# A change to a kernel

A Trainium2 kernel in raw Bass. Each change is traced through the code before it is run; then its result is given, and at the end why.

## The inputs

From the reference program:

~~~python
D_MODEL = 1024
BATCH = 1
SEQ = 512
DEPTH = 1
N_BRANCH = 4
BR_WIDTH = 512
CONV_K = 4
NORM_EPS = 1e-6
GDN_HEADS = 4
GDN_DK = 128
GDN_DV = 128
GDN_CHUNK = 64
GLA_HEADS = 4
GLA_DK = 64
GLA_DV = 128
GLA_LOWRANK = 16
GLA_GATE_NORMALIZER = 16.0
GLA_CHUNK = 64
SSD_HEADS = 8
SSD_HEADDIM = 64
SSD_STATE = 128
SSD_GROUPS = 2
SSD_CHUNK = 64
NSA_HEADS = 8
NSA_KV_HEADS = 2
NSA_HEADDIM = 64
CMP_BLOCK = 32
CMP_STRIDE = 16
SEL_BLOCK = 64
SEL_TOPK = 16
WINDOW = 512
NSA_QBLOCK = 64
FORCED_SCORE = 1e4
GDN_QK = GDN_HEADS * GDN_DK
GDN_V = GDN_HEADS * GDN_DV
GLA_K = GLA_HEADS * GLA_DK
GLA_V = GLA_HEADS * GLA_DV
SSD_INNER = SSD_HEADS * SSD_HEADDIM
SSD_BC = SSD_GROUPS * SSD_STATE
NSA_Q = NSA_HEADS * NSA_HEADDIM
NSA_KV = NSA_KV_HEADS * NSA_HEADDIM
D_IN = sum(w for _, w in IN_SPLITS)
F32 = jnp.float32
_first_inputs = first_inputs
_narrow_inputs = first_inputs
N_MEM = 256
ATTN_HEADS = 8
ATTN_HEAD_DIM = D_MODEL // 16
RET_HEADS = 4
RET_QK_DIM = D_MODEL // 16
def setup_inputs(seed=0):
    out = dict(first_inputs(seed))
    for name, value in second_inputs(seed + 1).items():
        if name != "x":
            out[name + "_2"] = value
    return out
def setup_inputs(seed=0):
    import zlib
    import numpy as np
    out = dict(_drawn_inputs(seed))
    spreads = {}
    factors = {'mem_2': 6.192,
     'norm_mix_w_2': 8.0,
     'attn_q_norm_w_2': 8.0,
     'attn_k_norm_w_2': 8.0,
     'ret_decay_f_2': 47.648,
     'ret_decay_b_2': 47.968,
     'ret_gn_w_2': 8.0,
     'norm_mem_w_2': 8.0,
     'norm_memkv_w_2': 8.0,
     'w_mq_2': 7.453,
     'w_mkv_2': 5.737,
     'mem_q_norm_w_2': 8.0,
     'mem_k_norm_w_2': 8.0,
     'w_mo_2': 5.932,
     'norm_moe_w_2': 8.0,
     'w_group_2': 3.023,
     'w_router_2': 2.929,
     'w_exp_gate_2': 2.768}
    for name, (base, spread) in spreads.items():
        noise = np.random.default_rng([zlib.crc32(name.encode()), seed]).standard_normal(out[name].shape)
        drawn = base * np.exp(spread * noise) if base else spread * noise
        out[name] = jnp.asarray(drawn.astype(out[name].dtype))
    for name, factor in factors.items():
        out[name] = (out[name] * factor).astype(out[name].dtype)
    return out
~~~

## The kernel

This version passes the check below. Parts that the changes do not touch are left out, as marked.

~~~python
import math
from contextlib import ExitStack
import numpy as np
import concourse.bass as bass
from concourse import mybir
F32 = mybir.dt.float32
I32 = mybir.dt.int32
U32 = mybir.dt.uint32
ALU = mybir.AluOpType
ACT = mybir.ActivationFunctionType
AX = mybir.AxisListType
P = 128
D = 1024
KD = D // P
SEQ = 512
NT = SEQ // P
# ... lines 17 to 34 left out
N_EXPERTS = 32
N_GROUPS = 4
FF = 512
SLOTS = 64
N_OVER = -(-((2 * SEQ - N_EXPERTS) // SLOTS) // 2) * 2
N_BLOCKS = N_EXPERTS + N_OVER
N_CMP = 31
SLOPES = [2.0 ** (-8.0 * (h + 1) / ALIBI_HEADS) for h in range(ALIBI_HEADS)]
BAND = SEQ + (NT - 1) * P
def shape_constants():
# ... lines 45 to 58 left out
    same = (p // 64) == (c // 64)
# ... lines 60 to 70 left out
    count = (a <= 64) * 1.0 + ((a % 4 == 0) & (a <= 256)) + (a % 16 == 0)
    t["mix_dist"] = -a
    t["mix_log"] = np.where(count > 0, np.log(np.maximum(count, 1)), MASKED)
    t["ahead"] = np.maximum(-dist, 0)
    t["ahead"] = np.maximum((band - (NT - 1) * P) - p, 0)
# ... lines 76 to 82 left out
    at = 0
    cols = []
    for k, v in t.items():
# ... lines 86 to 88 left out
        cols.append(v)
# ... lines 90 to 92 left out
        self.sem, self.n, self.base = sem, 0, 0
    def up(self, by=1):
        self.n += by
        return self.sem, by
    def at(self, k):
        return self.sem, self.base + k
    def now(self):
        return self.sem, self.n
class Core:
# ... lines 102 to 110 stand in the diff
        self.achain = n("scalar_step")
        self.gchain = n("gpsimd_step")
        self.ready = n("product_ready")
# ... lines 114 to 126 stand in the diff
    def ps(self, stack, name, shape=(P, SEQ), dt=F32):
# ... lines 128 to 134 stand in the diff
        at, n = self.const_at[name]
        return self.ins["shape_constants"][:, at:at + n]
def linker(eng, sig):
    def link(ins):
        ins.then_inc(*sig.up())
        eng.wait_ge(*sig.now())
        return ins
    return link
class Stream:
    def __init__(self, core, stack, slots, items):
# ... lines 145 to 151 stand in the diff
        _, _, a, b = self.items[n]
        return self.ring[:, n % self.slots, 0:a * b].rearrange("p (a b) -> p a b", a=a)
    def load(self, sp):
        n = self.issued
        key, src, _, _ = self.items[n]
        sp.dma_start(self.view(key), src).then_inc(*self.landed[n % self.slots].up(16))
        self.issued += 1
    def arrived(self, eng, key):
        n = self.at[key]
        eng.wait_ge(self.landed[n % self.slots].sem, 16 * (n // self.slots + 1))
    def refill(self, sp, key, wait=None):
        assert self.at[key] + self.slots == self.issued or self.issued >= len(self.items), key
        if self.issued < len(self.items):
            if wait:
                sp.wait_ge(*wait)
            self.load(sp)
def product_block(core, jobs, stream=None, loads=(), banks=6):
    nc = core.nc
    st = ExitStack()
    bank = [core.ps(st, f"bank{b}") for b in range(banks)]
# ... lines 172 to 174 left out
    for job in jobs:
        seen[job[2]] += 1
        nth.append(seen[job[2]])
    last_of = {}
    for j, job in enumerate(jobs):
        if job[0] is not None:
            last_of[job[0]] = j
    with core.block() as block:
        @block.sync
        def _(sp):
            for dst, src in loads:
                sp.dma_start(dst, src).then_inc(*core.dma.up(16))
            for key in sorted(last_of, key=lambda k: last_of[k]):
                stream.refill(sp, key, core.ready.at(last_of[key] + 1))
# ... lines 189 to 200 left out
        def reader(eng, which, chain):
            link = linker(eng, chain)
            if loads:
                eng.wait_ge(*core.dma.at(16 * len(loads)))
            for j, (_, _, e, read) in enumerate(jobs):
                if e == which:
                    eng.wait_ge(*core.ready.at(j + 1))
                    read(link, bank[j % banks]).then_inc(*free[which].up())
        @block.vector
        def _(dve):
            reader(dve, "v", core.vchain)
        @block.scalar
        def _(act):
            reader(act, "a", core.achain)
    st.close()
def sum_of(nc, out, pairs):
    for n, (lhsT, rhs) in enumerate(pairs):
        last = nc.tensor.matmul(out, lhsT, rhs, start=(n == 0), stop=(n == len(pairs) - 1))
    return last
def copy_on(nc, which, out, in_):
    return nc.vector.tensor_copy(out, in_) if which == "v" else nc.scalar.copy(out, in_)
def transpose_job(core, srcs, dst, which, gain=None, item=None):
# ... lines 223 to 225 left out
    def fill(bank):
        for i, s in enumerate(srcs):
            last = nc.tensor.transpose(bank[0:n, i * m:(i + 1) * m], s, core.ident[0:m, 0:m])
# ... lines 229 to 239 left out
def channel_major(core, stream, src, item, cols, m, ntok=SEQ, kd=KD):
# ... lines 241 to 245 left out
def token_major(core, stream, src, item, tile, cols, n, kd=KD):
# ... lines 247 to 251 left out
def rms_rows(core, src, tiles, dst):
# ... lines 253 to 259 left out
    with core.block() as block:
        @block.scalar
        def _(act):
            link = linker(act, core.achain)
            for t in range(tiles):
                link(nc.scalar.activation(sq[:], src[:, t, :], ACT.Square, accum_out=ss[:, t:t + 1]))
            nc.scalar.activation(rs[:], ss[:], ACT.Sqrt, scale=1.0 / D, bias=core.eps[:, 0:1]).then_inc(*rooted.up())
# ... lines 267 to 274 left out
def norm_to_channels(core, src, tiles, gain, hT, keep=None):
    st = ExitStack()
    xn = keep if keep is not None else core.sb(st, "normed", [P, tiles, D])
# ... lines 278 to 283 left out
def norm_channels(core, chunks, group, eps, gains, per_head, ntok=SEQ, mean=True):
# ... lines 285 to 291 left out
    bank = [core.ps(st, f"sums{b}") for b in range(2)]
# ... lines 293 to 337 left out
    bank = [core.ps(st, f"raw{b}") for b in range(4)]
# ... lines 339 to 344 left out
        def _(sp):
            for key in sorted(last_of, key=lambda k: last_of[k]):
                stream.refill(sp, key, core.ready.at(last_of[key] + 1))
# ... lines 348 to 371 left out
        def _(act):
            for j, (_, _, dst, w) in enumerate(chunks):
                act.wait_ge(*convolved.at(j + 1))
                nc.scalar.activation(dst, acc[:, j % 3, :], ACT.Silu,
                                     bias=bias[:, w:w + 1] if bias is not None else 0.0).then_inc(*activated.up())
    st.close()
def merge_branch(core, stream, hT, yT, n, merged):
# ... lines 379 to 382 left out
    gate = core.sb(st, "gate", [P, 3, SEQ])
    part = core.sb(st, "part", [P, 3, SEQ])
    gated, multiplied, added = core.sig("gate_ready"), core.sig("branch_gated"), core.sig("branch_added")
    jobs = [(half, t) for half in range(2) for t in range(NT)]
    w_br = stream.view(f"w_br{n}")
    with core.block() as block:
        @block.sync
        def _(sp):
            stream.refill(sp, f"merge{n}_0", core.ready.at(NT))
            stream.refill(sp, f"merge{n}_1", core.ready.at(2 * NT))
            stream.refill(sp, f"w_br{n}", None)
        @block.tensor
        def _(pe):
            stream.arrived(pe, f"w_br{n}")
            for j, (half, t) in enumerate(jobs):
                stream.arrived(pe, f"merge{n}_{half}")
                if j >= 3:
                    pe.wait_ge(*gated.at(j - 2))
# ... lines 401 to 405 left out
        def _(act):
            for j in range(len(jobs)):
# ... lines 408 to 410 left out
                nc.scalar.activation(gate[:, j % 3, :], gate_bank[j % 3][:], ACT.Sigmoid).then_inc(*gated.up())
        @block.vector
        def _(dve):
            for j, (half, t) in enumerate(jobs):
                dve.wait_ge(*gated.at(j + 1))
# ... lines 416 to 427 left out
def gate_with_z(core, stream, hT, item, y, out=None):
    nc = core.nc
    st = ExitStack()
    bank = [core.ps(st, f"z{b}") for b in range(4)]
    z = core.sb(st, "z", [P, 2, SEQ])
    gated, used = core.sig("z_ready"), core.sig("z_used")
    with core.block() as block:
        @block.sync
        def _(sp):
            stream.refill(sp, item, core.ready.at(NT))
        @block.tensor
        def _(pe):
            stream.arrived(pe, item)
            for t in range(NT):
                token_major(core, stream, hT, item, t, 0, SEQ)(bank[t]).then_inc(*core.ready.up())
        @block.scalar
        def _(act):
            for t in range(NT):
# ... lines 446 to 448 left out
                nc.scalar.activation(z[:, t % 2, :], bank[t][:], ACT.Silu).then_inc(*gated.up())
        @block.vector
        def _(dve):
            for t in range(NT):
                dve.wait_ge(*gated.at(t + 1))
                nc.vector.tensor_tensor(y[:, t, :], y[:, t, :], z[:, t % 2, :], ALU.mult).then_inc(*used.up())
# ... lines 455 to 489 left out
        def fill(bank, t=t):
# ... lines 491 to 528 left out
    bank = core.ps(st, "sums")
# ... lines 530 to 534 left out
        def _(pe):
            nc.tensor.matmul(bank[:, 0:n], upto, rate[:].rearrange("p t h -> p (t h)"), start=True, stop=True)
            nc.tensor.matmul(bank[:, n:2 * n], core.ones, rate[:].rearrange("p t h -> p (t h)"), start=True, stop=True
                             ).then_inc(*summed.up())
# ... lines 539 to 546 left out
        def _(act):
            act.wait_ge(*split.at(1))
            nc.scalar.activation(e_rest[:], tot[:], ACT.Exp)
            nc.scalar.activation(e_cum[:], cum[:], ACT.Exp)
            nc.scalar.activation(e_total[:].rearrange("p t h -> p (t h)"), bank[:, n:2 * n], ACT.Exp)
    st.close()
def gdn(core, stream, hT, dec, y):
# ... lines 554 to 561 left out
    inner = ExitStack()
# ... lines 563 to 566 left out
        def _(sp):
            sp.dma_start(taps[:], ins["conv_a"]).then_inc(*core.dma.up(16))
            sp.wait_ge(*core.dma.at(16))
# ... lines 570 to 581 left out
    inner = ExitStack()
    rows = [core.ps(inner, f"rows{b}") for b in range(2)]
# ... lines 584 to 595 left out
        def _(sp):
            sp.dma_start(strict[:], core.const("strict_bias")).then_inc(*core.dma.up(16))
            sp.dma_start(causal[:], core.const("causal_biasT")).then_inc(*core.dma.up(16))
# ... lines 599 to 649 left out
    inner = ExitStack()
# ... lines 651 to 656 left out
    first = [core.ps(psum_in, f"first{b}") for b in range(2)]
# ... lines 658 to 665 left out
        def _(sp):
            for lvl in range(7):
                sp.dma_start(level[:, lvl, :], core.const(f"level{lvl}")).then_inc(*core.dma.up(16))
            sp.wait_ge(*core.dma.at(16 * 7))
        @block.vector
        def _(dve):
            for t in range(NT):
                nc.vector.tensor_copy(four(inv[:, t, :]), core.ident.unsqueeze(1).to_broadcast([P, H, P]))
                nc.vector.tensor_copy(four(invT[:, t, :]), core.ident.unsqueeze(1).to_broadcast([P, H, P]))
# ... lines 675 to 736 left out
    scaled, solved, kept = core.sig("kv_scaled"), core.sig("kv_solved"), core.sig("kv_kept")
# ... lines 738 to 761 left out
        def _(act):
            for t in range(NT):
                act.wait_ge(*solved.at(t + 1))
                nc.scalar.copy(u[:, t, :], u_bank[t % 2][:])
                nc.scalar.copy(wT[:, t, :], w_bank[t % 2][:]).then_inc(*kept.up())
# ... lines 767 to 771 left out
    y_bank = [core.ps(psum_in, f"y{b}") for b in range(2)]
    s_bank = core.ps(psum_in, "ds")
# ... lines 774 to 810 left out
        def _(act):
            for t in range(NT):
                act.wait_ge(*stepped.at(t + 1))
                nc.scalar.copy(y[:, t, :], y_bank[t % 2][:]).then_inc(*written.up())
# ... lines 815 to 817 left out
def gla(core, stream, hT, gkT, y):
    nc, ins = core.nc, core.ins
    st = ExitStack()
    H, DK, DV = 4, 64, 128
# ... lines 822 to 831 left out
        def read(link, bank, t=t):
# ... lines 833 to 839 left out
        jobs.append((None, lambda bank, t=t: nc.tensor.matmul(bank[:, 0:256], gkT[:, t * P:(t + 1) * P], w_gk[:],
                                                              start=True, stop=True), "v",
                     lambda link, bank, t=t: nc.vector.tensor_tensor(gk[:, t, :], bank[:, 0:256], b_gk[:], ALU.add)))
    product_block(core, jobs, stream, loads=[(w_gk[:], ins["w_gk"][0]), (b_gk[:], ins["b_gk"].to_broadcast([P, 256]))]
                  + [(mats[:, i, :], core.const(x)) for i, x in enumerate(names)])
    inner = ExitStack()
# ... lines 846 to 849 left out
        def _(dve):
            link = linker(dve, core.vchain)
            dve.wait_ge(*logged.at(1))
            link(nc.vector.scalar_tensor_tensor(out=gk[:], in0=gk[:], scalar=0.0, in1=mag[:], op0=ALU.min, op1=ALU.subtract))
            nc.vector.tensor_scalar(gk[:], gk[:], 1.0 / 16.0, None, ALU.mult)
        @block.scalar
        def _(act):
            link = linker(act, core.achain)
            link(nc.scalar.activation(mag[:], gk[:], ACT.Abs))
            link(nc.scalar.activation(mag[:], mag[:], ACT.Exp, scale=-1.0))
            nc.scalar.activation(mag[:], mag[:], ACT.Ln, bias=core.one[:, 0:1]).then_inc(*logged.up())
    inner.close()
    inner = ExitStack()
# ... lines 863 to 880 left out
        def _(act):
            act.wait_ge(*summed.at(1))
            nc.scalar.activation(dec[:], tot[0:DK, 0:NT * H], ACT.Exp)
        @block.vector
        def _(dve):
            nc.vector.memset(state[:], 0.0)
    sums = [core.ps(inner, f"sums{b}") for b in range(3)]
# ... lines 888 to 914 left out
        near, far, y_bank, s_bank = (core.ps(psum_in, x) for x in ("near", "far", "y", "ds"))
# ... lines 916 to 951 left out
            def _(act):
                act.wait_ge(*stepped.at(1))
                nc.scalar.copy(y[:, t, :], y_bank[:])
# ... lines 955 to 957 left out
def ssd(core, stream, hT, dec, y):
    nc, ins = core.nc, core.ins
    st = ExitStack()
    H, HD = 8, 64
# ... lines 962 to 966 left out
    inner = ExitStack()
    xT = core.sb(inner, "xT", [P, 4, SEQ])
# ... lines 969 to 972 left out
        def _(sp):
            sp.dma_start(taps[:], ins["conv_c"]).then_inc(*core.dma.up(16))
            sp.dma_start(bias[:], ins["conv_bias_c"]).then_inc(*core.dma.up(16))
            sp.dma_start(skip[:], ins["d_skip_c"].to_broadcast([P, H])).then_inc(*core.dma.up(16))
            sp.wait_ge(*core.dma.at(48))
# ... lines 978 to 983 left out
    inner = ExitStack()
# ... lines 985 to 990 left out
    rows = [core.ps(inner, f"rows{b}") for b in range(2)]
# ... lines 992 to 994 left out
    per = lambda ap: ap.rearrange("p (h c) -> p h c", h=H)
# ... lines 996 to 999 left out
        def _(sp):
            sp.dma_start(causal[:], core.const("causal_biasT")).then_inc(*core.dma.up(16))
# ... lines 1002 to 1070 left out
        def _(act):
            for t in range(NT):
                act.wait_ge(*spread.at(t + 1))
                nc.scalar.activation(decay[:, t % 2], decay[:, t % 2], ACT.Exp).then_inc(*exped.up())
    inner.close()
    st.close()
def attention(core, jobs, tables=()):
# ... lines 1078 to 1090 left out
    scored, maxed, exped, transposed, turned, mixed, written, tabled = (core.sig(x) for x in names)
# ... lines 1092 to 1154 left out
                    link(nc.vector.tensor_scalar(inv[:, i:i + 1], inv[:, i:i + 1], job["gate"], None, ALU.mult))
# ... lines 1156 to 1193 left out
    at = (NT - 1 - tile) * P
    return table[:, at:at + n]
def nsa(core, stream, hT, gates, y):
    nc, ins = core.nc, core.ins
    st = ExitStack()
    HD = 64
# ... lines 1200 to 1206 left out
    inner = ExitStack()
# ... lines 1208 to 1237 left out
        jobs.append((None, lambda bank, c=c: sum_of(nc, bank[0:HD, 0:1], [(w1[c][:, l, :], pos[c][:, l:l + 1]) for l in range(32)]),
                     "a", lambda link, bank, i=i: nc.scalar.copy(pb[:, i:i + 1], bank[0:HD, 0:1])))
    for i, c in enumerate(("k", "v")):
        def fill(bank, c=c):
# ... lines 1242 to 1244 left out
        def read(link, bank, i=i, c=c):
# ... lines 1246 to 1251 left out
    product_block(core, jobs, loads=loads)
# ... lines 1253 to 1261 left out
    inner = ExitStack()
# ... lines 1263 to 1268 left out
        def _(sp):
            sp.dma_start(dist[:], core.const("causal_dist")).then_inc(*core.dma.up(16))
            sp.dma_start(cdist[:], core.const("cmp_dist")).then_inc(*core.dma.up(16))
            sp.wait_ge(*core.dma.at(32))
    jobs, tables = [], []
    for h in range(8):
        g, lo = h // 4, (h // 4) * HD
        rows = slice(lo, lo + HD)
# ... lines 1277 to 1280 left out
        for t in range(NT):
# ... lines 1282 to 1285 left out
            for b, (kT, vv) in enumerate(((ksT, vs), (kwT, vw))):
                n = (t + 1) * P
                jobs.append(dict(q=q, k=[kT[rows, 0:n]], n=n, bias=band_of(table[:, h % 2, :], t, n),
                                 v=[(P, vv[:, c, rows]) for c in range(t + 1)], dv=HD, out=out,
                                 gate=gates[:, t, 3 * h + 1 + b:3 * h + 2 + b], add=True, table=h))
# ... lines 1291 to 1296 left out
    for half, item in enumerate(items):
# ... lines 1298 to 1312 left out
        def _(dve):
            link = linker(dve, core.vchain)
            for t in range(NT):
                link(nc.vector.tensor_tensor(out[:, t, :], out[:, t, :], gain, ALU.mult))
                nc.vector.tensor_tensor(x[:, t, :], x[:, t, :], out[:, t, :], ALU.add)
def mixer(core, stream, hT, y):
    nc, ins = core.nc, core.ins
    st = ExitStack()
    HD = 64
# ... lines 1322 to 1334 left out
    product_block(core, jobs, stream, loads=[(half_ones[:], core.const("half_ones")), (gq[:], ins["mix_qk_gain"])])
    with core.block() as block:
        @block.vector
        def _(dve):
            nc.vector.tensor_scalar(gq[:, 0:1], gq[:, 0:1], HD ** -0.5, None, ALU.mult)
    norm_channels(core, [[qT[:, c, :]] for c in range(4)] + [[kT[:, c, :]] for c in range(4)], half_ones[:],
                  core.eps[:, 0:1], [gq[:, 0:1]] * 4 + [gq[:, 1:2]] * 4, HD)
    inner = ExitStack()
# ... lines 1343 to 1347 left out
        def _(sp):
            sp.dma_start(dist[:], core.const("mix_dist")).then_inc(*core.dma.up(16))
            sp.dma_start(logs[:], core.const("mix_log")).then_inc(*core.dma.up(16))
            sp.wait_ge(*core.dma.at(32))
    jobs, tables = [], []
    for h in range(8):
        lo = (h % 2) * HD
        rows = slice(lo, lo + HD)
# ... lines 1356 to 1371 left out
    ahead = core.sb(st, "ahead", [P, BAND])
# ... lines 1373 to 1385 left out
    product_block(core, jobs, stream, loads=[
        (lg[:, 0:4], ins["ret_decay_f_2"].to_broadcast([P, 4])), (lg[:, 4:8], ins["ret_decay_b_2"].to_broadcast([P, 4])),
        (ahead[:], core.const("ahead")), (behind[:], core.const("behind")), (gn[:], ins["ret_gn_w_2"].to_broadcast([P, SEQ]))])
# ... lines 1389 to 1408 left out
    inner = ExitStack()
    s_bank = [core.ps(inner, f"scores{b}") for b in range(4)]
    y_bank = [core.ps(inner, f"y{b}") for b in range(NT)]
    sT = core.sb(inner, "scoresT", [P, 2, NT, SEQ])
    scored, decayed, mixed, written = core.sig("ret_scored"), core.sig("ret_decayed"), core.sig("ret_mixed"), core.sig("ret_written")
    with core.block() as block:
# ... lines 1415 to 1446 left out
        def _(act):
            for j in range(H * NT):
                h, i = j // NT, j % NT
                act.wait_ge(*mixed.at(j + 1))
                nc.scalar.copy(y[:, i, SEQ + h * P:SEQ + (h + 1) * P], y_bank[i][:, 0:P]).then_inc(*written.up())
# ... lines 1452 to 1463 left out
    saved, core.eps = core.eps, core.gn_eps
    head_rms(core, ret, H, P, gn[:].rearrange("p (h w) -> p h w", h=H))
    core.eps = saved
    gate_with_z(core, stream, hT, "mix_rg", ret)
    st.close()
def cross_attention(core, stream, hT, memT, yT_or_y):
# ... lines 1470 to 1472 left out
    H, HD = 4, 256
# ... lines 1474 to 1479 left out
    for half in range(2):
# ... lines 1481 to 1483 left out
    for half in range(2):
# ... lines 1485 to 1487 left out
    for half in range(2):
        for t in range(2):
            jobs.append((f"mem_v{half}", token_major(core, stream, memT, f"mem_v{half}", t, 0, SEQ), "va"[t % 2],
                         lambda link, bank, half=half, t=t: copy_on(nc, "va"[t % 2], v[:, t, half * SEQ:(half + 1) * SEQ], bank[:])))
    product_block(core, jobs, stream, loads=[(g[:], ins["mem_qk_gain"])])
    with core.block() as block:
        @block.vector
        def _(dve):
            nc.vector.memset(zero[:], 0.0)
            nc.vector.tensor_scalar(g[:, 0:2], g[:, 0:2], HD ** -0.5, None, ALU.mult)
# ... lines 1498 to 1509 left out
def route(core, hT, w_route, slots, gates, over_expert, n_over):
    nc = core.nc
    st = ExitStack()
    sb = lambda n, s, dt=F32: core.sb(st, n, s, dt)
# ... lines 1514 to 1519 left out
    pick = [sb(f"pick{c}", [P, NT, N_EXPERTS]) for c in range(2)]
    both = sb("both", [P, NT, N_EXPERTS])
    jobs = []
    for t in range(NT):
        def fill(bank, t=t):
            return sum_of(nc, bank[:, 0:36], [(hT[:, k, t * P:(t + 1) * P], w_route[:, k, :]) for k in range(KD)])
        def read(link, bank, t=t):
# ... lines 1527 to 1530 left out
    product_block(core, jobs, loads=[(iota[:], core.const("iota")), (below[:], core.const("below"))])
    bc = lambda ap, n: ap.unsqueeze(2).to_broadcast([P, NT, n])
    row = lambda a, n: iota[:, a:a + n].unsqueeze(1).to_broadcast([P, NT, n])
# ... lines 1534 to 1568 left out
        def _(act):
            act.wait_ge(*chosen.at(1))
            nc.scalar.activation(diff[:], diff[:], ACT.Exp)
            nc.scalar.activation(gexp[:], gexp[:], ACT.Exp).then_inc(*exped.up())
    rank_bank, cnt_bank, base_bank = (core.ps(st, n) for n in ("ranks", "counts", "bases"))
    rank, cnt = sb("rank", [P, NT, N_EXPERTS]), sb("cnt", [N_EXPERTS, 1])
    more, over, incl = sb("more", [N_EXPERTS, 8]), sb("over", [N_EXPERTS, 1]), sb("incl", [N_EXPERTS, 1])
    past = sb("past", [N_EXPERTS, N_OVER])
    first, later = sb("first", [P, N_EXPERTS]), sb("later", [P, N_EXPERTS])
# ... lines 1578 to 1582 left out
    with core.block() as block:
        @block.tensor
        def _(pe):
# ... lines 1586 to 1588 left out
            sum_of(nc, cnt_bank[0:E, 0:1], [(both[:, t, :], core.ones[:, 0:1]) for t in range(NT)]).then_inc(*ranked.up())
            pe.wait_ge(*counted.at(1))
            nc.tensor.matmul(base_bank[:, 0:E], over[:, 0:1].to_broadcast([E, P]), below[0:E, 0:E], start=True, stop=True)
            nc.tensor.matmul(base_bank[0:E, E:E + 1], core.upto[0:E, 0:E], over[:], start=True, stop=True).then_inc(*based.up())
# ... lines 1593 to 1597 left out
        def _(dve):
# ... lines 1599 to 1602 left out
            nc.vector.tensor_reduce(over[:], more[:], AX.X, ALU.add).then_inc(*counted.up())
# ... lines 1604 to 1607 left out
            nc.vector.tensor_scalar(past[:], iota[0:E, 0:N_OVER], incl[:, 0:1], None, ALU.is_ge).then_inc(*compared.up())
# ... lines 1609 to 1621 left out
def moe(core, x, gain):
    nc, ins = core.nc, core.ins
    st = ExitStack()
    xn = core.sb(st, "xn", [P, NT, D])
    slots = core.sb(st, "slots", [P, NT, 2])
    slot_rows = core.sb(st, "slot_rows", [P, NT, 2], U32)
    gates = core.sb(st, "gates", [P, NT, 2])
    over = core.sb(st, "over_expert", [1, N_OVER + 1], I32)
    expert_rows = nc.dram_tensor("expert_rows", (N_BLOCKS * SLOTS, D), F32).ap()
# ... lines 1631 to 1635 left out
    view = {(kind, b): ring[kind, b][:].rearrange("p (k n) -> p k n", k=(KD if kind != "down" else 4))
            for b in range(2) for kind in kinds}
    landed = {(kind, b): core.sig(f"expert_{kind}{b}_landed") for b in range(2) for kind in kinds}
    zero = core.sb(st, "zero_rows", [P, D])
    cleared, cleared_dma = core.sig("zero_rows_cleared"), core.sig("overflow_rows_zeroed")
    with core.block() as block:
        @block.vector
        def _(dve):
            nc.vector.memset(zero[:], 0.0).then_inc(*cleared.up())
        @block.sync
        def _(sp):
            sp.wait_ge(*cleared.at(1))
            for r in range(N_EXPERTS * SLOTS, N_BLOCKS * SLOTS, P):
                sp.dma_start(expert_rows[r:r + P, :], zero[:]).then_inc(*cleared_dma.up(16))
            for e in range(2):
                for kind in kinds:
                    sp.dma_start(view[kind, e], w[kind][e]).then_inc(landed[kind, e].sem, 16)
    inner = ExitStack()
    hT = core.sb(inner, "hT", [P, KD, SEQ])
    w_route = core.sb(inner, "w_route", [P, KD, 36])
    norm_to_channels(core, x, NT, gain, hT, keep=xn)
    with core.block() as block:
        @block.sync
        def _(sp):
            sp.dma_start(w_route[:, :, 0:4], ins["w_group_2"][0].rearrange("(k p) n -> p k n", p=P)).then_inc(*core.dma.up(16))
            sp.dma_start(w_route[:, :, 4:36], ins["w_router_2"].rearrange("(k p) n -> p k n", p=P)).then_inc(*core.dma.up(16))
            sp.wait_ge(*core.dma.at(32))
    route(core, hT, w_route, slots, gates, over, None)
# ... lines 1664 to 1683 stand in the diff
        def _(sp):
            sp.dma_start(iota[:], core.const("iota")).then_inc(*core.dma.up(16))
# ... lines 1686 to 1764 stand in the diff
            with sp.Fori(0, PAIRS - 1) as i:
                for b in range(2):
                    load(sp, (i, 2 + b), b, bass.ds(i * 2 + 2 + b, 1))
# ... lines 1768 to 1853 stand in the diff
    fetched, added = core.sig("expert_rows_fetched"), core.sig("expert_rows_added")
    with core.block() as block:
        @block.gpsimd
        def _(pool):
            for t in range(NT):
                for c in range(2):
                    pool.indirect_dma_start(got[2 * t + c][:], None, expert_rows,
                                            bass.IndirectOffsetOnAxis(ap=slot_rows[:, t, c:c + 1], axis=0)
# ... lines 1862 to 1872 left out
def build_program(nc, ins, out, dbg=None, upto=99):
    core = Core(nc, ins, out, dbg)
    core.const_at = CONST_AT
    top = ExitStack()
    ident = core.sb(top, "ident", [P, P])
# ... lines 1878 to 1881 left out
    one = core.sb(top, "one", [P, 1])
    core.ident, core.ones, core.upto, core.eps, core.gn_eps, core.one = ident[:], ones[:], upto_m[:], eps, gn_eps, one
# ... lines 1884 to 1887 left out
    def cols(name, at, n, src=w_in):
# ... lines 1889 to 1892 left out
    def halves(name, src, base=0):
# ... lines 1894 to 1910 left out
                def _(sp):
                    sp.dma_start(core.dbg[name], ap).then_inc(*core.dma.up(16))
                    sp.wait_ge(*core.dma.at(16))
    xin = ins["x"][0].rearrange("(t p) d -> p t d", p=P)
    body = ExitStack()
# ... lines 1916 to 1927 left out
        def _(dve):
            nc.vector.memset(eps[:], EPS)
            nc.vector.memset(gn_eps[:], GN_EPS)
            nc.vector.memset(one[:], 1.0)
# ... lines 1932 to 1939 left out
    inner = ExitStack()
# ... lines 1941 to 1958 left out
    def finish_branch(n, y, head_norm, z, order):
        st = ExitStack()
        gain = core.sb(st, "gain", [P, SEQ])
        heads, width, src = head_norm
        if heads:
            with core.block() as block:
                @block.sync
                def _(sp):
                    sp.dma_start(gain[:, 0:width], src.to_broadcast([P, width])).then_inc(*core.dma.up(16))
                    sp.wait_ge(*core.dma.at(16))
# ... lines 1969 to 1998 left out
    inner = ExitStack()
    gain = core.sb(inner, "gain", [P, D])
    to_channels(core, merged, hT, KD)
    project_out(core, stream, hT, ("w_out0", "w_out1"), merged, False)
    with core.block() as block:
        @block.sync
        def _(sp):
            sp.dma_start(gain[:], ins["norm_post"].to_broadcast([P, D])).then_inc(*core.dma.up(16))
            sp.wait_ge(*core.dma.at(16))
# ... lines 2008 to 2023 left out
    inner = ExitStack()
# ... lines 2025 to 2028 left out
        def _(sp):
            sp.dma_start(mem[:], ins["mem_2"][0].rearrange("(t p) d -> p t d", p=P)).then_inc(*core.dma.up(16))
            sp.wait_ge(*core.dma.at(16))
# ... lines 2032 to 2043 left out
def finish_program(core, top, body, b, x):
    with core.block() as block:
        @block.sync
        def _(sp):
            sp.dma_start(core.out[0].rearrange("(t p) d -> p t d", p=P), x[:]).then_inc(*core.stored.up(16))
            sp.wait_ge(*core.stored.at(16))
# ... lines 2050 to 2082 left out
~~~

## The check

Each version is built for the chip and then run in the instruction-level simulator with its race detector on. The run must end, and the outputs must be finite and agree with the reference within bounds. A version can fail by a data race, a semaphore race, a deadlock, NaN or inf, wrong values, a read of memory that it has not written, or a refusal by the build. The simulator fills memory that was never written with NaN and refuses most reads of bytes that still belong to an earlier tile.

## Change 1, to the kernel above

~~~diff
--- before.py
+++ after.py
@@ -102,9 +102,9 @@
     def __init__(self, nc, ins, out, dbg=None):
         self.nc, self.ins, self.out, self.dbg = nc, ins, out, dbg or {}
         self.stack = ExitStack()
-        self.signals = []
+        self.counters = []
         self.names = {}
-        n = self.signal
+        n = self.new_counter
         self.dma = n("loads_landed")
         self.stored = n("stores_landed")
         self.vchain = n("vector_step")
@@ -114,13 +114,13 @@
         self.vfree = n("bank_read_by_vector")
         self.afree = n("bank_read_by_scalar")
         self.uid = 0
-    def signal(self, name):
+    def new_counter(self, name):
         s = Signal(self.stack.enter_context(self.nc.semaphore(name)))
-        self.signals.append(s)
+        self.counters.append(s)
         self.names[name] = s
         return s
     def sig(self, name):
-        return self.names[name] if name in self.names else self.signal(name)
+        return self.names[name] if name in self.names else self.new_counter(name)
     def sb(self, stack, name, shape, dt=F32):
         self.uid += 1
         return stack.enter_context(self.nc.sbuf_tensor(f"{name}_{self.uid}", shape, dt))
@@ -128,7 +128,7 @@
         self.uid += 1
         return stack.enter_context(self.nc.psum_tensor(f"{name}_{self.uid}", list(shape), dt))
     def block(self):
-        for s in self.signals:
+        for s in self.counters:
             s.base = s.n
         return self.nc.Block()
     def const(self, name):
@@ -145,7 +145,7 @@
         self.core, self.slots, self.items = core, slots, items
         self.ring = core.sb(stack, "weight_ring", [P, slots, 4096])
         self.at = {key: n for n, (key, _, _, _) in enumerate(items)}
-        self.landed = [core.signal(f"weights_in_slot{s}") for s in range(slots)]
+        self.landed = [core.new_counter(f"weights_in_slot{s}") for s in range(slots)]
         self.issued = 0
     def view(self, key):
         n = self.at[key]
@@ -1664,20 +1664,29 @@
     inner.close()
     inner = ExitStack()
     sb = lambda n, s, dt=F32: core.sb(inner, n, s, dt)
+    HB = SLOTS
+    top_half, low_half = slice(0, HB), slice(HB, P)
+    halves = (top_half, low_half)
     iota = sb("iota", [P, P])
     landed_mark = sb("landed_mark", [1, 1])
     rel = sb("slot_in_block", [P, NT, 2])
     pick = [[sb(f"pick{b}_{c}", [P, NT, SLOTS]) for c in range(2)] for b in range(2)]
+    picked_rows = [sb(f"picked_rows{b}", [P, SEQ]) for b in range(2)]
     xT = [sb(f"xT{b}", [P, KD, SLOTS]) for b in range(2)]
-    act_t = [sb(f"act{b}", [P, 4, SLOTS]) for b in range(2)]
-    gated = [sb(f"gated{b}", [P, 4, SLOTS]) for b in range(2)]
-    rows = [sb(f"rows{b}", [SLOTS, D]) for b in range(2)]
-    x_bank = [core.ps(inner, f"x{b}") for b in range(2)]
+    silu_up = [sb(f"silu{b}", [P, FF]) for b in range(2)]
+    inner_act = [sb(f"gated{b}", [P, FF]) for b in range(2)]
+    actT = [sb(f"actT{b}", [P, 4, SLOTS]) for b in range(2)]
+    rows = [sb(f"rows{b}", [P, SEQ]) for b in range(2)]
+    pick_bank = [core.ps(inner, f"picked{b}") for b in range(2)]
     h_bank = [core.ps(inner, f"h{b}") for b in range(2)]
-    y_bank = [[core.ps(inner, f"y{b}_{h}") for h in range(2)] for b in range(2)]
-    names = ("moe_picked", "moe_gathered", "moe_tokens", "moe_hidden", "moe_silu", "moe_gated", "moe_rows", "moe_rows_read")
+    y_bank = [core.ps(inner, f"y{b}") for b in range(2)]
+    xT_bank = core.ps(inner, "xT_turned")
+    actT_bank = core.ps(inner, "act_turned")
+    names = ("moe_picked", "moe_gathered", "moe_rows_kept", "moe_rows_turned", "moe_tokens", "moe_hidden", "moe_silu",
+             "moe_gated", "moe_act_turned", "moe_act_kept", "moe_rows", "moe_rows_read")
     pick_step = core.sig("moe_pick_step")
-    picked, gathered, tokens, hidden, silu, gated_s, rows_s, read_s = (core.sig(n) for n in names)
+    all_signals = [core.sig(n) for n in names]
+    picked, gathered, kept, turned, tokens, hidden, silu, gated, act_turned, act_kept, rows_s, read_s = all_signals
     stored = [core.sig(f"moe_rows_stored{b}") for b in range(2)]
     with core.block() as block:
         @block.sync
@@ -1686,79 +1695,115 @@
             sp.wait_ge(*core.dma.at(16))
         @block.vector
         def _(dve):
-            nc.vector.tensor_scalar(rel[:], slots[:], float(SLOTS), None, ALU.add).then_inc(read_s.sem, 1)
+            nc.vector.tensor_scalar(rel[:], slots[:], float(SLOTS), None, ALU.add)
+            for s in all_signals:
+                dve.sem_inc(s.sem, 1)
+            for s in stored:
+                dve.sem_inc(s.sem, 32)
             nc.vector.tensor_copy(slot_rows[:], slots[:])
     def count(j, per, more):
         i, c = j
         return i * (2 * per) + (c * per + more)
+    def passed(eng, signal, j, back=0):
+        eng.wait_ge(signal.sem, count(j, 1, 2 - back))
     def load(sp, j, b, expert):
         for kind in kinds:
-            sp.wait_ge((rows_s if kind == "down" else hidden).sem, count(j, 1, -1))
+            passed(sp, rows_s if kind == "down" else hidden, j, 2)
             sp.dma_start(view[kind, b], w[kind][expert].rearrange("e p k n -> (e p) k n")).then_inc(landed[kind, b].sem, 16)
+    def gather(pe, j, b, first=False):
+        passed(pe, picked, j)
+        if not first:
+            passed(pe, kept, j, 2)
+        for t in range(NT):
+            for h, half in enumerate(halves):
+                last = nc.tensor.matmul(pick_bank[b][half, :], pick[b][0][:, t, :], xn[:, t, h * SEQ:(h + 1) * SEQ],
+                                        start=(t == 0), stop=(t == NT - 1))
+        last.then_inc(gathered.sem, 1)
+    def turn_rows(pe, j, b, first=False):
+        passed(pe, kept, j)
+        if not first:
+            passed(pe, tokens, j, 1)
+        for k in range(KD):
+            half = halves[k // 4]
+            last = nc.tensor.transpose(xT_bank[:, k * HB:(k + 1) * HB], picked_rows[b][half, (k % 4) * P:(k % 4 + 1) * P],
+                                       core.ident[half, half])
+        last.then_inc(turned.sem, 1)
+    def expand(pe, j, b, uses, first=False):
+        passed(pe, tokens, j)
+        if not first:
+            passed(pe, gated, j, 2)
+        for kind in ("gate", "up"):
+            pe.wait_ge(landed[kind, b].sem, uses * 16)
+        for k in range(KD):
+            for kind, half in (("gate", top_half), ("up", low_half)):
+                last = nc.tensor.matmul(h_bank[b][half, :], xT[b][:, k, :], view[kind, b][:, k, :],
+                                        start=(k == 0), stop=(k == KD - 1))
+        last.then_inc(hidden.sem, 1)
+    def turn_act(pe, j, b, first=False):
+        passed(pe, gated, j)
+        if not first:
+            passed(pe, act_kept, j, 1)
+        for f in range(4):
+            last = nc.tensor.transpose(actT_bank[:, f * HB:(f + 1) * HB], inner_act[b][low_half, f * P:(f + 1) * P],
+                                       core.ident[low_half, low_half])
+        last.then_inc(act_turned.sem, 1)
+    def contract(pe, j, b, uses, first=False):
+        passed(pe, act_kept, j)
+        if not first:
+            passed(pe, read_s, j, 2)
+        pe.wait_ge(landed["down", b].sem, uses * 16)
+        for f in range(4):
+            for h, half in enumerate(halves):
+                last = nc.tensor.matmul(y_bank[b][half, :], actT[b][:, f, :], view["down", b][:, f, h * SEQ:(h + 1) * SEQ],
+                                        start=(f == 0), stop=(f == 3))
+        last.then_inc(rows_s.sem, 1)
     def pick_tokens(dve, j, b, first=False):
         nc.vector.tensor_scalar(rel[:], rel[:], -float(SLOTS), None, ALU.add).then_inc(pick_step.sem, 1)
         dve.wait_ge(pick_step.sem, count(j, 3, 1))
         if not first:
-            dve.wait_ge(gathered.sem, count(j, 1, -1))
+            passed(dve, gathered, j, 2)
         for c in range(2):
             nc.vector.tensor_tensor(pick[b][c][:], iota[:, 0:SLOTS].unsqueeze(1).to_broadcast([P, NT, SLOTS]),
                                     rel[:, :, c:c + 1].to_broadcast([P, NT, SLOTS]), ALU.is_equal).then_inc(pick_step.sem, 1)
         dve.wait_ge(pick_step.sem, count(j, 3, 3))
         nc.vector.tensor_tensor(pick[b][0][:], pick[b][0][:], pick[b][1][:], ALU.add).then_inc(picked.sem, 1)
     def take_tokens(dve, j, b, first=False):
-        dve.wait_ge(gathered.sem, count(j, 1, 1))
+        passed(dve, turned, j)
         if not first:
-            dve.wait_ge(hidden.sem, count(j, 1, -1))
-        nc.vector.tensor_tensor(xT[b][:], x_bank[b][:].rearrange("p (k s) -> p k s", k=KD),
+            passed(dve, hidden, j, 2)
+        nc.vector.tensor_tensor(xT[b][:], xT_bank[:].rearrange("p (k s) -> p k s", k=KD),
                                 gain.unsqueeze(2).to_broadcast([P, KD, SLOTS]), ALU.mult).then_inc(tokens.sem, 1)
     def gate_hidden(dve, j, b, first=False):
-        dve.wait_ge(silu.sem, count(j, 1, 1))
+        passed(dve, silu, j)
         if not first:
-            dve.wait_ge(rows_s.sem, count(j, 1, -1))
-        nc.vector.tensor_tensor(gated[b][:].rearrange("p k s -> p (k s)"), act_t[b][:].rearrange("p k s -> p (k s)"),
-                                h_bank[b][:, 256:512], ALU.mult).then_inc(gated_s.sem, 1)
-    def gather(pe, j, b, first=False):
-        pe.wait_ge(picked.sem, count(j, 1, 1))
+            passed(dve, act_turned, j, 2)
+        nc.vector.tensor_tensor(inner_act[b][low_half, :], silu_up[b][low_half, :], h_bank[b][low_half, :], ALU.mult
+                                ).then_inc(gated.sem, 1)
+    def keep_rows(act, j, b, first=False):
+        passed(act, gathered, j)
         if not first:
-            pe.wait_ge(tokens.sem, count(j, 1, -1))
-        for k in range(KD):
-            last = sum_of(nc, x_bank[b][:, k * SLOTS:(k + 1) * SLOTS],
-                          [(xn[:, t, k * P:(k + 1) * P], pick[b][0][:, t, :]) for t in range(NT)])
-        last.then_inc(gathered.sem, 1)
-    def expand(pe, j, b, uses, first=False):
-        pe.wait_ge(tokens.sem, count(j, 1, 1))
+            passed(act, turned, j, 2)
+        nc.scalar.copy(picked_rows[b][:], pick_bank[b][:]).then_inc(kept.sem, 1)
+    def take_silu(act, j, b, first=False):
+        passed(act, hidden, j)
         if not first:
-            pe.wait_ge(gated_s.sem, count(j, 1, -1))
-        for i, kind in enumerate(("gate", "up")):
-            pe.wait_ge(landed[kind, b].sem, uses * 16)
-            for f in range(4):
-                at = i * 256 + f * SLOTS
-                last = sum_of(nc, h_bank[b][:, at:at + SLOTS],
-                              [(view[kind, b][:, k, f * P:(f + 1) * P], xT[b][:, k, :]) for k in range(KD)])
-        last.then_inc(hidden.sem, 1)
-    def contract(pe, j, b, uses, first=False):
-        pe.wait_ge(gated_s.sem, count(j, 1, 1))
+            passed(act, gated, j, 2)
+        nc.scalar.activation(silu_up[b][low_half, :], h_bank[b][top_half, :], ACT.Silu).then_inc(silu.sem, 1)
+    def keep_act(act, j, b, first=False):
+        passed(act, act_turned, j)
         if not first:
-            pe.wait_ge(read_s.sem, count(j, 1, 0))
-        pe.wait_ge(landed["down", b].sem, uses * 16)
-        for h in range(2):
-            last = sum_of(nc, y_bank[b][h][0:SLOTS, :],
-                          [(gated[b][:, f, :], view["down", b][:, f, h * SEQ:(h + 1) * SEQ]) for f in range(4)])
-        last.then_inc(rows_s.sem, 1)
-    def take_silu(act, j, b, first=False):
-        act.wait_ge(hidden.sem, count(j, 1, 1))
-        if not first:
-            act.wait_ge(gated_s.sem, count(j, 1, -1))
-        nc.scalar.activation(act_t[b][:].rearrange("p k s -> p (k s)"), h_bank[b][:, 0:256], ACT.Silu).then_inc(silu.sem, 1)
-    def store_rows(act, j, b, uses, first=False):
-        act.wait_ge(rows_s.sem, count(j, 1, 1))
-        if not first:
-            act.wait_ge(stored[b].sem, (uses - 1) * 16)
-        nc.scalar.copy(rows[b][:, 0:SEQ], y_bank[b][0][0:SLOTS, :])
-        nc.scalar.copy(rows[b][:, SEQ:D], y_bank[b][1][0:SLOTS, :]).then_inc(read_s.sem, 1)
-        act.wait_ge(read_s.sem, count(j, 1, 2))
-        act.dma_start(expert_rows[bass.ds(count(j, SLOTS, 0), SLOTS), :], rows[b][:]).then_inc(stored[b].sem, 16)
+            passed(act, rows_s, j, 2)
+        nc.scalar.copy(actT[b][:].rearrange("p f s -> p (f s)"), actT_bank[:, 0:4 * HB]).then_inc(act_kept.sem, 1)
+    def store_rows(act, j, b, uses):
+        passed(act, rows_s, j)
+        act.wait_ge(stored[b].sem, uses * 32)
+        nc.scalar.copy(rows[b][:], y_bank[b][:]).then_inc(read_s.sem, 1)
+        passed(act, read_s, j)
+        for h, half in enumerate(halves):
+            act.dma_start(expert_rows[bass.ds(count(j, SLOTS, 0), SLOTS), h * SEQ:(h + 1) * SEQ], rows[b][half, :]
+                          ).then_inc(stored[b].sem, 16)
     PAIRS = N_EXPERTS // 2
+    END = (0, N_EXPERTS - 1)
     with core.block() as block:
         @block.sync
         def _(sp):
@@ -1768,86 +1813,98 @@
         @block.tensor
         def _(pe):
             gather(pe, (0, 0), 0, True)
+            turn_rows(pe, (0, 0), 0, True)
+            gather(pe, (0, 1), 1, True)
             expand(pe, (0, 0), 0, 1, True)
+            turn_rows(pe, (0, 1), 1)
+            turn_act(pe, (0, 0), 0, True)
             with pe.Fori(0, PAIRS - 1) as i:
                 for b, ahead in ((1, 0), (0, 1)):
                     j, before, after = (i, 1 + ahead), (i, ahead), (i, 2 + ahead)
-                    gather(pe, j, b)
+                    gather(pe, after, 1 - b)
                     contract(pe, before, 1 - b, i + 1)
                     expand(pe, j, b, i + 1 + ahead)
-            n = (0, N_EXPERTS - 1)
-            gather(pe, n, 1)
+                    turn_rows(pe, after, 1 - b)
+                    turn_act(pe, j, b)
             contract(pe, (0, N_EXPERTS - 2), 0, PAIRS)
-            expand(pe, n, 1, PAIRS)
-            contract(pe, n, 1, PAIRS)
+            expand(pe, END, 1, PAIRS)
+            turn_act(pe, END, 1)
+            contract(pe, END, 1, PAIRS)
         @block.vector
         def _(dve):
             pick_tokens(dve, (0, 0), 0, True)
+            pick_tokens(dve, (0, 1), 1, True)
             take_tokens(dve, (0, 0), 0, True)
-            pick_tokens(dve, (0, 1), 1, True)
+            pick_tokens(dve, (0, 2), 0)
             gate_hidden(dve, (0, 0), 0, True)
+            take_tokens(dve, (0, 1), 1, True)
             with dve.Fori(0, PAIRS - 1) as i:
                 for b, ahead in ((1, 0), (0, 1)):
-                    j, before, after = (i, 1 + ahead), (i, ahead), (i, 2 + ahead)
-                    take_tokens(dve, j, b)
-                    pick_tokens(dve, after, 1 - b)
+                    j, after, later = (i, 1 + ahead), (i, 2 + ahead), (i, 3 + ahead)
+                    pick_tokens(dve, later, b)
                     gate_hidden(dve, j, b)
-            take_tokens(dve, (0, N_EXPERTS - 1), 1)
-            gate_hidden(dve, (0, N_EXPERTS - 1), 1)
+                    take_tokens(dve, after, 1 - b)
+            gate_hidden(dve, END, 1)
         @block.scalar
         def _(act):
+            keep_rows(act, (0, 0), 0, True)
+            keep_rows(act, (0, 1), 1, True)
             take_silu(act, (0, 0), 0, True)
+            keep_act(act, (0, 0), 0, True)
             with act.Fori(0, PAIRS - 1) as i:
                 for b, ahead in ((1, 0), (0, 1)):
                     j, before, after = (i, 1 + ahead), (i, ahead), (i, 2 + ahead)
+                    keep_rows(act, after, 1 - b)
                     store_rows(act, before, 1 - b, i + 1)
                     take_silu(act, j, b)
+                    keep_act(act, j, b)
             store_rows(act, (0, N_EXPERTS - 2), 0, PAIRS)
-            take_silu(act, (0, N_EXPERTS - 1), 1)
-            store_rows(act, (0, N_EXPERTS - 1), 1, PAIRS)
+            take_silu(act, END, 1)
+            keep_act(act, END, 1)
+            store_rows(act, END, 1, PAIRS)
             for b in range(2):
-                act.wait_ge(stored[b].sem, 16 * PAIRS)
+                act.wait_ge(stored[b].sem, 32 * (PAIRS + 1))
+    def overflow(eng, body):
+        n_over = eng.value_load(over[0:1, N_OVER:N_OVER + 1], min_val=0, max_val=N_OVER)
+        with eng.Fori(0, N_OVER // 2) as i:
+            with eng.If(i * 2 < n_over):
+                for b in range(2):
+                    body(i, (i, N_EXPERTS + b), b)
     with core.block() as block:
         @block.sync
         def _(sp):
-            n_over = sp.value_load(over[0:1, N_OVER:N_OVER + 1], min_val=0, max_val=N_OVER)
-            with sp.Fori(0, N_OVER // 2) as i:
-                with sp.If(i * 2 < n_over):
-                    for b in range(2):
-                        expert = sp.value_load(over[0:1, bass.ds(i * 2 + b, 1)], min_val=0, max_val=N_EXPERTS - 1)
-                        load(sp, (i, N_EXPERTS + b), b, bass.ds(expert, 1))
+            def body(i, j, b):
+                expert = sp.value_load(over[0:1, bass.ds(i * 2 + b, 1)], min_val=0, max_val=N_EXPERTS - 1)
+                load(sp, j, b, bass.ds(expert, 1))
+            overflow(sp, body)
         @block.tensor
         def _(pe):
-            n_over = pe.value_load(over[0:1, N_OVER:N_OVER + 1], min_val=0, max_val=N_OVER)
-            with pe.Fori(0, N_OVER // 2) as i:
-                with pe.If(i * 2 < n_over):
-                    for b in range(2):
-                        j = (i, N_EXPERTS + b)
-                        gather(pe, j, b)
-                        expand(pe, j, b, i + PAIRS + 1)
-                        contract(pe, j, b, i + PAIRS + 1)
-        @block.vector
-        def _(dve):
-            n_over = dve.value_load(over[0:1, N_OVER:N_OVER + 1], min_val=0, max_val=N_OVER)
-            with dve.Fori(0, N_OVER // 2) as i:
-                with dve.If(i * 2 < n_over):
-                    for b in range(2):
-                        j = (i, N_EXPERTS + b)
-                        pick_tokens(dve, j, b)
-                        take_tokens(dve, j, b)
-                        gate_hidden(dve, j, b)
+            def body(i, j, b):
+                gather(pe, j, b)
+                turn_rows(pe, j, b)
+                expand(pe, j, b, i + PAIRS + 1)
+                turn_act(pe, j, b)
+                contract(pe, j, b, i + PAIRS + 1)
+            overflow(pe, body)
+        @block.vector
+        def _(dve):
+            def body(i, j, b):
+                pick_tokens(dve, (i, N_EXPERTS + b + 1), 1 - b)
+                take_tokens(dve, j, b)
+                gate_hidden(dve, j, b)
+            overflow(dve, body)
         @block.scalar
         def _(act):
             act.wait_ge(*cleared_dma.now())
-            n_over = act.value_load(over[0:1, N_OVER:N_OVER + 1], min_val=0, max_val=N_OVER)
-            with act.Fori(0, N_OVER // 2) as i:
-                with act.If(i * 2 < n_over):
-                    for b in range(2):
-                        j = (i, N_EXPERTS + b)
-                        take_silu(act, j, b)
-                        store_rows(act, j, b, i + PAIRS + 1)
-                        act.wait_ge(stored[b].sem, (i + PAIRS + 1) * 16)
+            def body(i, j, b):
+                keep_rows(act, j, b)
+                take_silu(act, j, b)
+                keep_act(act, j, b)
+                store_rows(act, j, b, i + PAIRS + 1)
+                act.wait_ge(stored[b].sem, (i + PAIRS + 2) * 32)
+                if b == 1:
                     nc.scalar.copy(landed_mark[:], iota[0:1, 0:1])
+            overflow(act, body)
     inner.close()
     inner = ExitStack()
     got = [core.sb(inner, f"got{b}", [P, D]) for b in range(2 * NT)]
~~~

### Trace

1. Hunks in diff order.
- `signals`/`signal` become `counters`/`new_counter` in `Core`, `sig`, `block` and `Stream`.
- MoE buffers: adds `picked_rows`, `silu_up`, `inner_act`, `actT`; `rows` becomes [128,512]. PSUM: `pick_bank`×2, `h_bank`×2, `y_bank`×2, `xT_bank`, `actT_bank`. There are 12 signals plus `pick_step`.
- Presets: `sem_inc` of 1 on the 12 signals and of 32 on `stored`.
- `passed` replaces hand counts; gather and expand swap operands; `turn_rows`, `turn_act`, `keep_rows`, `keep_act` are new; the store becomes two DMAs.
- Main loop: the tensor, vector and scalar streams change, and `pick_tokens` runs further ahead.
- Overflow loop: shared `overflow`, with picks one job ahead.

2. Rename. `self.counters` is set before `n = self.new_counter` is called. `sig`, `block` and `Stream` use the new names, and no other printed line uses the old ones. In `moe`, `gated` is now a signal; its buffer is `inner_act`, used in `gate_hidden` and `turn_act`. The order of `names` matches the unpacking of `all_signals`.

3. Space. PSUM holds 2+2+2+1+1 = 8 banks of [128,512] fp32, exactly eight. `route`'s stack is not printed to its end, but the old version also took 2+2+4 = 8 here. SBUF per partition: old xT, act, gated, rows = 4096+2048+2048+8192 = 16384; new = 4096 (`picked_rows`) + 4096 (`xT`) + 4096 + 4096 + 2048 + 4096 = 22528. With `pick` at 4096 and the small tiles, this scope is about 27.5 KB. The later scope on the same outer stack takes `got`, 8×4096 = 32768 bytes, and fits already.

4. Counts. A preset of 1 makes the value j+2 after job j. `passed(..., j)` waits for j+2; back=2 waits for j, meaning job j-2 is done; back=1 waits for j+1. For `contract` job 0 the wait is 0. For `expand` job 1, `gated` must be ≥1, which the preset gives. `pick_step` gets no preset, and its counts 3j+1 and 3j+3 match its own increments.

5. `stored[b]`: preset 32, then two DMAs of 16 per job. Job 0 waits for 32; job 2 (uses 2) waits for 64, so both halves of job 0 are in; the end waits for 32·17 = 544 = 32+16·32. Could one half's increments stand in for the other's? Only the full total is awaited before new DMAs are issued, so no partial total is used. The Trainium skill's DMA page says a DMA semaphore must be 0 at first DMA use, and here it is 32. The sums stay multiples of 16 and the preset is in an earlier block; whether a tool refuses the preset is not shown. This remains a small risk.

6. Gather. `pick[b][0][:, t, :]` is [128,64] and the moving operand `xn` is [128,512], so the output is [64,512] at partition 0 or 64. Two accumulation groups are open at once in one bank: does one `start` clear the other? The PSUM page gives the zero region as bank × written quadrants; 0–63 and 64–127 are disjoint quadrants. It also lets different column tiles access one bank. The groups are independent. The same holds for `expand` (gate top, up low) and `contract`.

7. `turn_rows`. Chunk k reads half k//4, columns (k%4)·128, which is model column k·128; the output [128,64] lands at k·64, the layout `take_tokens` expects. `core.ident[half, half]` is a 64×64 identity starting on the same partitions as the data.

8. Suspicion: k=3 reads partitions 0–63 and k=4 reads 64–127, so these are row tiles 0 and 64, both writing `xT_bank` over all four quadrants with no wait between. The PSUM page warns that different row tiles must not access one bank at once, and reports a collision measured for such writes. Column ranges 192:256 and 256:320 do not overlap, so no bytes clash, and both are on TensorE's queue, whose matmuls the TensorE page describes as starting and completing in program order. That order does not exclude overlap: the page gives starts about 4 ns apart for distinct row groups. So it is a real chip hazard. Whether the race detector models two writes from the same engine is not shown. It stays open.

9. `turn_act` uses only the low half, so only row tile 64 writes `actT_bank`. `contract` takes `actT[b][:, f, :]` against `down` chunk f, the old feature order f·128+p.

10. Partition moves. `take_silu` reads `h_bank[b][top_half]` and writes `silu_up[b][low_half]`: 64 partitions, starting at 0 and 64, both quadrant starts. `gate_hidden` has everything at 64 and one PSUM input. The unwritten top halves of `silu_up` and `inner_act` are never read. `pick_bank` and `y_bank` are filled in both halves before their full copies.

11. PSUM reuse. `pick_bank[b]`: gather j waits `kept` j-2. `xT_bank`: `turn_rows` j waits `tokens` j-1. `h_bank[b]`: expand waits `gated` j-2; gate follows silu, so the two readers do not overlap. `actT_bank`: waits `act_kept` j-1. `y_bank[b]`: contract waits `read_s` j-2. Each reader waits for the producer's last matmul.

12. SBUF reuse. `picked_rows`: `keep_rows` waits `turned` j-2. `xT`: `hidden` j-2. `silu_up`: `gated` j-2. `inner_act`: `act_turned` j-2. `actT`: `rows_s` j-2. `rows`: `stored`. `pick`: `gathered` j-2. Weights: `hidden` or `rows_s` j-2.

13. First trips. PE: gather 0, turn 0, gather 1, expand 0, turn 1, turn_act 0. DVE: pick 0, pick 1, take 0, pick 2, gate 0, take 1. ACT: keep 0, keep 1, silu 0, keep_act 0. Pick 2 needs only gathered 0; turn_act 0 needs gated 0, which needs silu 0; keep_act 0 follows. No cycle.

14. Trip i=0, b=1: PE gather 2, contract 0, expand 1, turn 2, turn_act 1; ACT keep 2, store 0, silu 1, keep_act 1; DVE pick 3, gate 1, take 2. Turn_act 1 needs gated 1, available before DVE reaches take 2, which needs turned 2. A middle trip, i=7, b=0: j=16, after=17, later=18 into slot 0. Last, i=14, b=0: later=32, after=31, expand 30 with uses 16. The tail does contract 30, expand 31, turn_act 31, contract 31, matched by store 30, silu 31, keep_act 31, store 31 and gate 31.

15. Overflow. Job 32 was picked in the main loop, so DVE picks 33 (gathered 31), then takes and gates 32. `rel` drops by 64 once per pick in unbroken order. Store 32 waits 17·32 and then 18·32. Loads for 32 wait for hidden and rows of 30. If nothing overflows, job 32's pick is simply unused.

16. Output. Each half goes to its own 512 columns of rows 64j..64j+63, after `passed(act, read_s, j)`. The final waits precede the fetch.

17. Ranking: no schedule-certain fault was found in counts, buffers or values. The riskiest access is the row-tile change at `xT_bank`, a chip collision hazard with disjoint bytes on one in-order queue; the preset on `stored` comes second. `passed(pe, tokens, j, 1)` closes the cross-engine reuse of that bank but not step 8's overlap. The forecast is a pass, with a PSUM conflict as the main alternative.

Verdict before the run: it passes the check (chance of passing: 66 in 100).

### Result

The version failed with a data race.

~~~text
PsumBankConflict: PSUM bank conflict (core 0): PE WRITE(xT_turned_591) and the earlier PE WRITE(xT_turned_591) both use PSUM bank 6, partitions 0-31, and nothing orders them: the earlier instruction is PE instruction #3796 and engine PE is only synchronized with PE instructions through #3792. PSUM collision: two Tensor Engine matmuls from different row tiles (stationary operands at SBUF partitions 0 and 64, tiling mode 64x128) write the same PSUM bank quadrant (partitions 0-127 and 0-127) without ordering. The PE array runs different row tiles of one tiling mode concurrently; on trn2 this is NRT error 1004 (PSUM_COLLISION) at 4 or more fp32 columns per matmul and silently wrong sums at 1-2 columns.
Prior Instruction I-12488 :  PE Matmult out=[dt.float32@xT_turned_591_set+192:[[512, 128], [1, 64]]] in=[dt.float32@ident_1_set:[[128, 64], [1, 64]], dt.float32@picked_rows0_573_set+384:[[512, 64], [1, 128]]] start_tensor_calc=True stop_tensor_calc=True is_transpose=True tile_size=(64, 128) tile_position=(0, 0) 
Current Instruction I-12489 :  PE Matmult out=[dt.float32@xT_turned_591_set+256:[[512, 128], [1, 64]]] in=[dt.float32@ident_1_set+8256:[[128, 64], [1, 64]], dt.float32@picked_rows0_573_set+32768:[[512, 64], [1, 128]]] start_tensor_calc=True stop_tensor_calc=True is_transpose=True tile_size=(64, 128) tile_position=(64, 0) 
~~~

## Trying a fix

Step 8 found this fault and left it open. The message's two writes to `xT_turned_591`, at +192 from tile (0, 0) and +256 from tile (64, 0), are its k=3 and k=4. This repair makes k=4 wait for k=3's completion.

~~~diff
--- before.py
+++ after.py
@@ -1686,4 +1686,5 @@
              "moe_gated", "moe_act_turned", "moe_act_kept", "moe_rows", "moe_rows_read")
     pick_step = core.sig("moe_pick_step")
+    top_turned = core.sig("moe_top_rows_turned")
     all_signals = [core.sig(n) for n in names]
     picked, gathered, kept, turned, tokens, hidden, silu, gated, act_turned, act_kept, rows_s, read_s = all_signals
@@ -1728,4 +1729,7 @@
             last = nc.tensor.transpose(xT_bank[:, k * HB:(k + 1) * HB], picked_rows[b][half, (k % 4) * P:(k % 4 + 1) * P],
                                        core.ident[half, half])
+            if k == 3:
+                last.then_inc(top_turned.sem, 1)
+                pe.wait_ge(top_turned.sem, count(j, 1, 1))
         last.then_inc(turned.sem, 1)
     def expand(pe, j, b, uses, first=False):
~~~

The transpose k=3 now raises a counter of its own, and k=4 waits for j+1, so the row tiles cannot overlap. The return to row tile 0 in the next job already waits for `tokens`. The counter has no preset, rises once per job and continues through the overflow jobs, so the count is exact. The risks are one more semaphore and a second fault hidden behind this one, such as the preset on `stored`; both look smaller than the cure. Chance of passing: 84 in 100.

The patched version passed the check.

The pass confirms that ordering k=4 behind k=3 satisfies the detector, with no second fault showing; no chip ran the patched version. The patch cures the fault: one wait covers the only change of row tile inside a call. It gives up the overlap of the two groups of four transposes, and whatever follows on TensorE's queue waits too.

## Why change 1 failed

The rule, from the Trainium skill's PSUM page: TensorE writes from different row tiles of one tiling mode into one bank and quadrant need ordering, whatever columns they touch. Program order on one queue is not that ordering.

Before the change, `gather` filled `x_bank` from `xn` and `pick` operands on all 128 partitions, so one row tile wrote each bank.

On a chip the page reports error 1004 at 4 or more fp32 columns per matmul; this kernel was not run on one.

The trace in hindsight. Step 8 found the exact pair, called it "a real chip hazard", and then left it open because "Whether the race detector models two writes from the same engine is not shown". The message settles that point: the detector does model such a pair. Step 17 described the pair truly as "a chip collision hazard with disjoint bytes on one in-order queue", but was wrong to let that lower the risk, as what step 8 itself cites shows: the collision goes by bank and quadrant, and in-order completion does not stop overlap. `half` changes at k=4 on every call, so the unordered pair is certain. Step 17 did rank it as the riskiest access, but it was wrong to say that no schedule-certain fault was found, and the forecast of a pass was wrong with it.

Step 9 rightly cleared `turn_act`, whose writes all come from one row tile. The buffer totals 16384 and 22528 of step 3 recount correctly; its scope total is nearer 27.2 KB than 27.5 KB, which changes nothing. The `stored` preset of 32 that step 5 kept as a risk stands unchanged in the patched version and passes the simulator; the skill's DMA page still asks for 0 at first DMA use.

To carry over. When a change makes matmuls or transposes contract over part of the partitions, list each one's operand start partition, tiling mode and output bank: different row tiles of one tiling mode writing one bank and quadrant need ordering, even with disjoint columns on TensorE's in-order queue.
